# A change to a kernel

A Trainium2 kernel in raw Bass. Each change is traced through the code before it is run; then its result is given, and at the end why.

## The inputs

From the reference program:

~~~python
D_MODEL = 1024
BATCH = 1
SEQ = 1024
DEPTH = 2
N_EVEN = (DEPTH + 1) // 2
N_ODD = DEPTH // 2
DN_ALPHA = (2.0 * DEPTH) ** 0.25
DN_BETA = (8.0 * DEPTH) ** -0.25
RNN_WIDTH = D_MODEL // 2
RNN_HEADS = 8
RNN_HEAD_DIM = RNN_WIDTH // RNN_HEADS
CONV_WIDTH = 4
RG_C = 8.0
MLA_HEADS = 8
MLA_NOPE = 64
MLA_ROPE = 32
MLA_V = 64
MLA_Q_RANK = D_MODEL // 4
MLA_KV_RANK = D_MODEL // 8
MLA_WIDTH = MLA_HEADS * MLA_V
ROPE_THETA = 10000.0
Q_BLOCK = 128
AB_WIDTH = RNN_WIDTH + MLA_WIDTH
AB_IN = RNN_WIDTH + AB_WIDTH + MLA_Q_RANK + MLA_KV_RANK + MLA_ROPE
SSD_INNER = 2 * D_MODEL
SSD_HEAD_DIM = 64
SSD_HEADS = SSD_INNER // SSD_HEAD_DIM
SSD_GROUPS = 4
SSD_STATE = 128
SSD_CHUNK = 128
SSD_CONV_DIM = SSD_INNER + 2 * SSD_GROUPS * SSD_STATE
SSD_IN = SSD_INNER + SSD_CONV_DIM + SSD_HEADS
DEPTH_2 = 1
MIX_WIDTH = D_MODEL
ATTN_WIDTH = MIX_WIDTH // 2
SSM_WIDTH = MIX_WIDTH - ATTN_WIDTH
HEAD_DIM = 64
N_HEADS = ATTN_WIDTH // HEAD_DIM
BLOCK = 128
SSM_GROUP = 16
D_FF = 2816
def setup_inputs(seed=0):
    out = dict(first_inputs(seed))
    for name, value in second_inputs(seed + 1).items():
        if name != "x":
            out[name + "_2"] = value
    return out
def setup_inputs(seed=0):
    import zlib
    import numpy as np
    out = dict(_drawn_inputs(seed))
    spreads = {}
    factors = {'ab_conv_b': 2.693,
     'ab_gate_a_b': 8.0,
     'ab_gate_x_b': 8.0,
     'mla_q_norm': 8.0,
     'mla_kv_norm': 8.0,
     'ssd_conv_b': 4.148,
     'a_re_2': 200.0,
     'b_glu_2': 23.167,
     'ffn2_post_g_2': 3.542,
     'a_im_2': 33.296,
     'log_dt_2': 37.944,
     'b_re_2': 45.32,
     'b_im_2': 46.936,
     'c_re_2': 45.472,
     'c_im_2': 46.256}
    for name, (base, spread) in spreads.items():
        noise = np.random.default_rng([zlib.crc32(name.encode()), seed]).standard_normal(out[name].shape)
        drawn = base * np.exp(spread * noise) if base else spread * noise
        out[name] = __import__('jax').numpy.asarray(drawn.astype(out[name].dtype))
    for name, factor in factors.items():
        out[name] = (out[name] * factor).astype(out[name].dtype)
    return out
~~~

## The kernel

This version passes the check below. Parts that the changes do not touch are left out, as marked.

~~~python
from contextlib import ExitStack
import numpy as np
import concourse.bass as bass
from concourse import mybir
ACT = mybir.ActivationFunctionType
ALU = mybir.AluOpType
AX = mybir.AxisListType
F32 = mybir.dt.float32
F32R = mybir.dt.float32r
BF16 = mybir.dt.bfloat16
I32 = mybir.dt.int32
S = 1024
# ... lines 13 to 29 left out
class Queue:
# ... lines 31 to 52 left out
    def count(self):
        self.value, n = {}, 0
        for i, (_, signals) in enumerate(self.items):
# ... lines 56 to 83 left out
class Bank:
    def __init__(self, ap, index):
        self.ap = ap
        self.index = index
        self.free = []
# ... lines 89 to 92 left out
        self.free = free
# ... lines 94 to 96 left out
def flat(*tokens):
    out = []
    for t in tokens:
        if t is None:
            continue
        if isinstance(t, list):
            out += flat(*t)
        else:
            out.append(t)
    return out
def op(method):
    return lambda *a, **k: lambda e: method(e, *a, **k)
tt = op(lambda e, *a, **k: e.tensor_tensor(*a, **k))
# ... lines 110 to 155 left out
class Program:
    def __init__(self, nc, ctx, io, plan, kept):
# ... lines 158 to 163 left out
        self.PE, self.DV, self.AC, self.PO, self.SP, self.AD = (
            Queue(self.semaphore(n)) for n in ("pe", "dve", "act", "pool", "sp", "actdma"))
        ps = self.keep("ps", lambda: ctx.enter_context(nc.psum_tensor("ps", [128, 4096], F32)))
        self.ps = ps
        self.bank = [Bank(ps[:, 512 * i:512 * (i + 1)], i) for i in range(8)]
        self.page = [[] for _ in range(WORK_KB)]
        self.XH = self.at("XH", [128, 8, S], F32R, X_AT)
        self.XL = self.at("XL", [128, 8, S], F32R, X_AT + 32 * 1024)
        self.xready = [[[] for _ in range(8)] for _ in range(2)]
        self.xfree = [[[] for _ in range(8)] for _ in range(2)]
# ... lines 174 to 199 left out
    def take(self, name, shape, dt, kb):
        n = 1
        for s in shape[1:]:
            n *= s
        t = self.at(name, shape, dt, WORK_AT + kb * 1024)
        pages = range(kb, kb - (-n * (2 if dt == BF16 else 4) // 1024))
        assert pages[-1] < WORK_KB, (name, kb)
        free = []
        for p in pages:
            assert self.page[p] is not None, (name, p)
            free += [t for t in self.page[p] if t not in free]
            self.page[p] = None
        return Buf(t, pages, free)
# ... lines 213 to 218 left out
    def load(self):
        n = self.loaded
        s = n % NRAW
        name, _ = self.plan[n]
        free = self.split_done[n - NRAW] if n >= NRAW else None
        self.rawsem[s].dma(self.SP, self.raw[s][:, :, :].rearrange("p a b -> p (a b)"), self.io["units"][self.row[name]], free)
        self.loaded += 1
    def split(self, n):
# ... lines 227 to 230 left out
        free = self.unit_done[n - NSPLIT] if n >= NSPLIT else None
        if gain is None:
            th = self.AC(act(hi[:, :, :], raw[:, :, :], ACT.Copy), came, free)
            tl = self.DV(tt(lo[:, :, :], raw[:, :, :], hi[:, :, :].bitcast(F32), ALU.subtract), came, free, th)
        elif gain[1] == 1:
            g = self.col(gain[0])
            th = self.AC(act(hi[:, :, :], raw[:, :, :], ACT.Copy, scale=g), came, free, self.cols_ready)
            tl = self.DV(stt(lo[:, :, :], raw[:, :, :], g, hi[:, :, :].bitcast(F32), ALU.mult, ALU.subtract), came, free, th, self.cols_ready)
        elif gain[1] == 2:
            th, tl = [], []
            for k in range(2):
                g = self.col(gain[0] + k)
                half = slice(4 * k, 4 * (k + 1))
                th.append(self.AC(act(hi[:, half, :], raw[:, half, :], ACT.Copy, scale=g), came, free, self.cols_ready))
                tl = self.DV(stt(lo[:, half, :], raw[:, half, :], g, hi[:, half, :].bitcast(F32), ALU.mult, ALU.subtract), came, free, th[k], self.cols_ready)
            th = th[-1]
        else:
            ths = []
            for k in range(8):
                g = self.col(gain[0] + k)
                ths.append(self.AC(act(hi[:, k, :], raw[:, k, :], ACT.Copy, scale=g), came, free, self.cols_ready))
# ... lines 252 to 257 left out
    def pump(self):
        while len(self.units) < len(self.plan) and (len(self.units) < NSPLIT or len(self.unit_done) > len(self.units) - NSPLIT):
            while self.loaded < min(len(self.plan), len(self.units) + NRAW):
                self.load()
            self.split(len(self.units))
        while self.loaded < min(len(self.plan), len(self.units) + NRAW):
            self.load()
# ... lines 265 to 272 left out
    def done(self, token):
        self.unit_done.append(token)
# ... lines 275 to 282 left out
        PE = self.PE
        PE(mm(out, wh, xh, start=start, stop=False), *after)
        PE(mm(out, wh, xl, start=False, stop=False))
        return PE(mm(out, wl, xh, start=False, stop=stop))
# ... lines 287 to 319 left out
        io, DV, PO = self.io, self.DV, self.PO
# ... lines 321 to 326 left out
        t1 = DV(copy(self.mask_b[:, :], self.first_mask[:, :]), tm)
        t2 = DV(copy(self.ident_b[:, :], self.ident[:, :]), self.ident_ready)
# ... lines 329 to 356 left out
    def sum_state(self):
        return {"acc": self.acc_idle.pop(0), "n": 0, "ready": []}
# ... lines 359 to 361 left out
    def rstd(self, state, n, eps, bank, out, after_out, tok=None, after_tok=()):
        PE, DV, AC = self.PE, self.DV, self.AC
# ... lines 364 to 373 left out
        b.free = [t]
        t = DV(ts(y.bitcast(I32), v.bitcast(I32), -0.5, 1597463007.0, op0=ALU.mult, op1=ALU.add), t)
        for _ in range(3):
# ... lines 377 to 382 left out
        for _ in range(self.rate):
# ... lines 384 to 389 left out
        tc = AC(act(out, b.ap, ACT.Copy), tp, *after_out)
        b.free = [tc]
        return (tc, ttok) if tok is not None else tc
    def new_x(self, h, k, x, ready, square, bias=None):
        cut = slice(HALF * h, HALF * (h + 1))
        hi, lo = self.XH[:, k, cut], self.XL[:, k, cut]
        if bias is None:
            th = self.AC(act(hi, x, ACT.Copy), self.xfree[h][k], ready)
# ... lines 398 to 409 left out
        out, before = [], None
# ... lines 411 to 456 left out
    def tick(self, n=1):
        for _ in range(n * self.rate):
# ... lines 459 to 465 left out
    def layernorm(self, h, v, vready, total, g, b, bank, square, done):
        PE, DV, AC = self.PE, self.DV, self.AC
        rb = self.rb[h]
        ps = bank()
        tp = PE(mm(ps.ap, self.ones[:, :], self.acc[total["acc"]][:, :], start=True, stop=True), ps.free, total["ready"], self.ones_ready)
        self.sum_taken(total, tp)
        tm = AC(act(rb[:, :], ps.ap, ACT.Copy, scale=-1.0 / D), tp, self.rb_free[h])
        ps.free = [tm]
# ... lines 474 to 493 left out
        if sq:
            for _ in range(2 * self.rate):
# ... lines 496 to 506 left out
    def post_norm(self, h, y, ready, n, gain, bank, square, done, last=False):
        DV = self.DV
# ... lines 509 to 521 left out
        if last:
            out = []
            for k in range(8):
                a, t2, _ = tile(k)
# ... lines 526 to 531 left out
        if sq:
            for _ in range(2 * self.rate):
# ... lines 534 to 540 left out
    def project(self, unit, h, bank, M=128):
# ... lines 542 to 546 left out
    def half_tile(self, unit, h, bank, part, M=128):
# ... lines 548 to 553 left out
        DV, AC = self.DV, self.AC
# ... lines 555 to 579 left out
        t1 = DV(fill(csq[0:64, :], scale), csq.free)
# ... lines 581 to 585 left out
        DV = self.DV
# ... lines 587 to 596 left out
    def ab_columns(self):
        DV, AC = self.DV, self.AC
        d = self.dcols
        c, _ = self.columns["gate_a_b"]
        t = DV(ts(d[:, 0:8], self.cols[:, c:c + 8], 0.5, None, op0=ALU.mult), self.cols_ready)
        self.half_bias = [t]
        c, _ = self.columns["lam"]
        lam = self.cols[:, c:c + 4]
        neg, ex, z, z2, sp = d[:, 8:12], d[:, 12:16], d[:, 16:20], d[:, 20:24], d[:, 24:28]
        t1 = DV(ts(neg, lam, -1.0, None, op0=ALU.mult), self.cols_ready)
# ... lines 607 to 613 left out
    def ab_layer(self, square):
        PE, DV, AC, PO, SP, io = self.PE, self.DV, self.AC, self.PO, self.SP, self.io
# ... lines 616 to 631 left out
        for h in range(2):
# ... lines 633 to 635 left out
            tkv[h] = AC(act(ckv[:, cut], bank.ap, ACT.Copy), tp, ckv.free)
# ... lines 637 to 647 left out
        for h in range(2):
# ... lines 649 to 658 left out
            t5 = AC(act(krh[64:128, cut], s[64:128, :], ACT.Copy), t3, t4, krh.free)
# ... lines 660 to 670 left out
        for j in range(2):
            unit = self.unit(("ab", f"cq{j}"))
            for h in range(2):
# ... lines 674 to 676 left out
                tq[h][j] = AC(act(cq[:, j, cut], bank.ap, ACT.Copy), tp, cq.free)
# ... lines 678 to 697 left out
        for hd in range(8):
            qh, ql = out_[hd % 2]
            free = [(stage_sem[2 * (hd % 2)], stage_sem[2 * (hd % 2)].n), (stage_sem[2 * (hd % 2) + 1], stage_sem[2 * (hd % 2) + 1].n)] if hd >= 2 else flat(qh.free, ql.free, kr_saved if hd == 0 else None)
            parts = []
            for h in range(2):
                bank = self.next_bank(gemm)
                cut = slice(HALF * h, HALF * (h + 1))
                for j, u in enumerate((u0, u1)):
                    tp = self.mm3(bank.ap, u.hi[:, hd, :], u.lo[:, hd, :], cqh[:, j, cut], cql[:, j, cut], j == 0, j == 1,
# ... lines 707 to 710 left out
                t2 = AC(act(qh[:, cut], q[:, :], ACT.Copy), t1, free)
# ... lines 712 to 714 left out
            for j, b in enumerate((qh, ql)):
                saved.append(stage_sem[2 * (hd % 2) + j].dma(SP, io["s_q"][hd, j], b[:, :], parts))
# ... lines 717 to 724 left out
        for j in range(4):
# ... lines 726 to 728 left out
            for h in range(2):
# ... lines 730 to 732 left out
                t2 = AC(act(kh[:, cut], bank.ap, ACT.Copy), tp, free)
# ... lines 734 to 741 left out
        for i in range(8):
# ... lines 743 to 750 left out
            t2 = AC(act(v[:, :, 0:64], src, ACT.Copy), tp, free)
# ... lines 752 to 767 left out
    def latent(self, h, tiles, square, n, rb, ready):
# ... lines 769 to 771 left out
        for src, j, hi, lo in tiles:
# ... lines 773 to 776 left out
            t2 = self.AC(act(hh, s, ACT.Copy), t1, hi.free)
# ... lines 778 to 780 left out
    def rnn_in(self, i, xr, gemm):
        unit = self.unit(("ab", f"r{i}"))
        pad = self.PO(fill(xr[:, 0:3], 0.0), xr.free)
        out = [pad]
        for h in range(2):
            bank = self.next_bank(gemm)
            tp = self.project(unit, h, bank)
            t = self.AC(act(xr[:, 3 + HALF * h:3 + HALF * (h + 1)], bank.ap, ACT.Copy), tp, xr.free)
            bank.free = [t]
            out.append(t)
        self.done(tp)
        return out
    def rglru(self, xr, xr_ready, gemm):
        PE, DV, AC, SP = self.PE, self.DV, self.AC, self.SP
        d = self.dcols
        gates = self.ring(4, 5, 6)
        gh, gl = self.take("gth", [128, 8, 128], F32R, 77), self.take("gtl", [128, 8, 128], F32R, 81)
        unit = self.unit(("gates", 0))
        t = DV(copy(gh[:, :, :], unit.hi[:, :, :].bitcast(F32)), unit.ready, gh.free)
        t = tg = DV(copy(gl[:, :, :], unit.lo[:, :, :].bitcast(F32)), unit.ready, gl.free)
        self.done(t)
        gens = []
        for g in range(2):
            b = {n: self.take(f"{n}{g}", [128, S], F32R if n in ("xch", "xcl") else F32, 18 + 28 * g + 4 * i)
                 for i, n in enumerate(("xc", "xch", "xcl", "ta", "ti", "a", "z"))}
            b["y_sem"] = self.dmasem(f"yr{g}")
            gens.append(b)
        saved = []
        conv = [None] * 4
        free = [None, None]
        for i in range(4):
            b, x = gens[i % 2], xr[i % 2]
            xc, xch, xcl, ta, ti, a, z = (b[n] for n in ("xc", "xch", "xcl", "ta", "ti", "a", "z"))
            if i < 2:
                old = flat(*[b[n].free for n in ("xc", "xch", "xcl", "ta", "ti", "a", "z")])
            else:
                old = flat(free[i % 2])
            t = DV(ts(xc[:, :], x[:, 0:S], self.column("conv_w", i), self.column("conv_b", i), op0=ALU.mult, op1=ALU.add), xr_ready[i], old, self.cols_ready)
            for k in range(1, 4):
                t = DV(stt(xc[:, :], x[:, k:k + S], self.column("conv_w", 4 * k + i), xc[:, :], ALU.mult, ALU.add), t)
            conv[i] = t
            x.free = [t]
            t1 = AC(act(xch[:, :], xc[:, :], ACT.Copy), t, old)
            t2 = DV(tt(xcl[:, :], xc[:, :], xch[:, :].bitcast(F32), ALU.subtract), t1, old)
            if i + 2 < 4:
                xr_ready[i + 2] = self.rnn_in(i + 2, xr[i % 2], gemm)
            tz = []
            for w, dst in enumerate((ta, ti)):
                for h in range(2):
                    bank = self.next_bank(gates)
                    cut = slice(HALF * h, HALF * (h + 1))
                    tp = self.mm3(bank.ap, gh[:, 2 * i + w, :], gl[:, 2 * i + w, :], xch[:, cut], xcl[:, cut], True, True, bank.free, tg, t1, t2)
                    t = AC(act(dst[:, cut], bank.ap, ACT.Tanh, scale=0.5, bias=d[:, 4 * w + i:4 * w + i + 1]), tp, old, self.half_bias)
                    bank.free = [t]
                    tz.append(t)
            A, B = d[:, 28 + i:29 + i], d[:, 32 + i:33 + i]
            t_a = AC(act(a[:, :], ta[:, :], ACT.Exp, scale=A, bias=A), tz, self.decay_ready, old)
            t_T = AC(act(ta[:, :], ta[:, :], ACT.Tanh, scale=B, bias=B), t_a)
            t_z = AC(act(z[:, :], a[:, :], ACT.Square), t_a, old)
            t_z = DV(stt(z[:, :], z[:, :], 1.0, ta[:, :], ALU.add, ALU.mult), t_z, t_T)
            t_i = DV(stt(ti[:, :], ti[:, :], 1.0, xc[:, :], ALU.add, ALU.mult), tz)
            t_z = AC(act(z[:, :], z[:, :], ACT.Sqrt, scale=0.25, bias=self.tiny[:, 0:1]), t_z, self.tiny_ready)
            t_u = DV(tt(ti[:, :], ti[:, :], z[:, :], ALU.mult), t_i, t_z)
            t_h = DV(scan(ta[:, :], a[:, :], ti[:, :], 0.0, ALU.mult, ALU.add), t_u, t_a, t_z)
            unit = self.unit(("ab", f"g{i}"))
            for h in range(2):
                bank = self.next_bank(gemm)
                cut = slice(HALF * h, HALF * (h + 1))
                tp = self.project(unit, h, bank)
                t = AC(act(z[:, cut], bank.ap, ACT.Tanh, scale=0.5), tp, t_u)
                t = DV(stt(xc[:, cut], z[:, cut], 1.0, bank.ap, ALU.add, ALU.mult), t, t_i)
                bank.free = [t]
                t = DV(stt(a[:, cut], xc[:, cut], 0.5, ta[:, cut], ALU.mult, ALU.mult), t, t_h)
            self.done(tp)
            ty = b["y_sem"].dma(SP, self.io["s_y"][128 * i:128 * (i + 1), :], a[:, :], t)
            self.y_saved[i] = ty
            free[i % 2] = flat(ty, t)
        for g in range(2):
            for n in ("xc", "xch", "xcl", "ta", "ti", "a", "z"):
                self.give(gens[g][n], free[g])
        for i in range(2):
# ... lines 862 to 874 stand in the diff
        seq = [(hd, m) for hd in range(8) for m in range(4)]
        ops = {0: load(0), 1: load(1)}
        pfree = [flat(Pb.free)] * 8
        ptfree = [flat(pth[i].free, ptl[i].free) for i in range(NPT)]
# ... lines 879 to 884 stand in the diff
            hd, m = seq[n]
            o = ops[hd]
            tab = table(hd)
            i = 2 * m + w
            nk = 128 * (i + 1)
            slot = 2 * (n % 4) + w
            b0 = sbank[w][0]
            banks = [self.bank[b] for b in sbank[w][:(nk + 511) // 512]]
            for c in range(0, nk, 512):
                width = min(512, nk - c)
                dst = self.ps[:, 512 * b0 + c:512 * b0 + c + width]
                pp = passes(o, slice(128 * i, 128 * (i + 1)), slice(c, c + width))
                for x, (l, r) in enumerate(pp):
                    tp = PE(mm(dst, l, r, start=x == 0, stop=x == len(pp) - 1), banks[c // 512].free, o["ready"])
            s = stat[:, slot:slot + 1]
            t = DV(ttr(P[i], self.ps[:, 512 * b0:512 * b0 + nk], tab[0][:, S - nk:S], scale=1.0, scalar=3.0e38, op0=ALU.add, op1=ALU.min, accum_out=s),
                   tp, pfree[i], tab[1])
            tab[2].append(t)
            for b in banks:
                b.free = [t]
            def exp():
                te = AC(act(P[i], P[i], ACT.Exp, scale=-1.0, bias=s, accum_out=stat[:, 8 + slot:9 + slot]), t)
                def normalise():
                    t = DV(recip(stat[:, 16 + slot:17 + slot], stat[:, 8 + slot:9 + slot]), te)
                    ready.setdefault(n, []).append(DV(ts(P[i], P[i], stat[:, 16 + slot:17 + slot], None, op0=ALU.mult), t))
                later.append(normalise)
            later.append(exp)
        def flush():
            now, later[:] = list(later), []
            for f in now:
                f()
# ... lines 916 to 922 stand in the diff
                    src = self.zero[:, :] if kt > i else P[i][:, 128 * kt:128 * (kt + 1)]
                    t = PE(tr(bank.ap[:, 256 * kb + 128 * w:256 * kb + 128 * (w + 1)], src, self.ident[:, :]),
                           bank.free, ready[n], self.ident_ready, self.zero_ready)
            ptile = bank.ap.rearrange("p (a b) -> p a b", a=2)
            th = AC(act(pth[s][:, :, :], ptile, ACT.Copy), t, ptfree[s])
            tl = DV(tt(ptl[s][:, :, :], ptile, pth[s][:, :, :].bitcast(F32), ALU.subtract), th, ptfree[s])
            bank.free = [tl]
            if g == m:
                pfree[2 * m] = pfree[2 * m + 1] = [t]
            return [th, tl]
        def values(k, tok):
# ... lines 934 to 941 stand in the diff
                PE(mm(out, v, pth[s][:, kb, :], start=kt == 0, stop=False), bank.free if kt == 0 else None, tok, o["ready"])
                tp = PE(mm(out, v, ptl[s][:, kb, :], start=False, stop=kt == 2 * m + 1))
            ptfree[s] = [tp]
            if g < m:
                return
            if m == 3:
                o["release"](tp)
                if hd + 2 < 8:
                    ops[hd + 2] = load(hd + 2)
# ... lines 951 to 958 stand in the diff
                    yfree[m // 2] = finish(hd // 2, m // 2, yb, t2)
            add()
        groups = [(n, g) for n in range(len(seq)) for g in range(seq[n][1] + 1)]
        for n in range(2):
            for w in range(2):
                scores(n, w)
            flush()
        flush()
        token = {}
        for k, (n, g) in enumerate(groups):
            m = seq[n][1]
            token[k] = turn(k)
            flush()
            if n + 2 < len(seq):
                if g == 0:
# ... lines 974 to 984 stand in the diff
            self.give(ptl[i], ptfree[i])
        for i in range(2):
            self.give(otmp[i], otfree[i])
        self.give(yb, *yfree)
    def mla(self, saved):
        PE, DV, AC, SP, io = self.PE, self.DV, self.AC, self.SP, self.io
        mask = self.take("mla_mask", [128, S], F32, 40)
        mask_ready = self.dmasem("mask").dma(SP, mask[:, :], io["mask"], mask.free)
        gens = []
        for g in range(2):
            b = {n: self.take(f"mla_{n}{g}", [128, S], F32R, 20 * g + 4 * i) for i, n in enumerate(("qh", "ql", "kh", "kl"))}
            b["v"] = self.take(f"mla_v{g}", [128, 8, 128], F32R, 20 * g + 16)
            b["sem"] = [self.dmasem(f"mla{g}{i}") for i in range(7)]
            b["rope"] = [b["sem"][5 + i].dma(SP, b[n][64:128, :], io["s_kr"][i], saved, b[n].free) for i, n in enumerate(("kh", "kl"))]
            b["free"] = flat(*[b[n].free for n in ("qh", "ql", "kh", "kl", "v")])
            gens.append(b)
        def load(hd):
            b = gens[hd % 2]
            o = {"v": b["v"], "qh": b["qh"], "ql": b["ql"], "kh": b["kh"], "kl": b["kl"]}
            r = []
            for i, n in enumerate(("qh", "ql")):
                r.append(b["sem"][i].dma(SP, b[n][:, :], io["s_q"][hd, i], saved, b["free"]))
            for i, n in enumerate(("kh", "kl")):
                r.append(b["sem"][2 + i].dma(SP, b[n][0:64, :], io["s_k"][i, hd], saved, b["free"]))
            r.append(b["sem"][4].dma(SP, b["v"][:, :, :], io["s_v"][hd].rearrange("(a p) c -> p a c", p=128), saved, b["free"]))
            o["ready"] = r + b["rope"]
            def release(t):
                b["free"] = flat(t)
            o["release"] = release
            return o
        def passes(o, q, k):
            return [(o["qh"][:, q], o["kh"][:, k]), (o["qh"][:, q], o["kl"][:, k]), (o["ql"][:, q], o["kh"][:, k])]
        mask_used = []
        s = self.take("gate_s", [128, S], F32, 80)
        state = {"s_ready": [[], []], "s_free": [flat(s.free), flat(s.free)], "unit": None}
        def filler(n):
            if n % 8 not in (0, 4):
                return
            h = (n % 8) // 4
            bank = self.bank[(n + 1) % 2]
            if h == 0:
                state["unit"] = self.unit(("ab", f"g{4 + n // 8}"))
            tp = self.project(state["unit"], h, bank)
            cut = slice(HALF * h, HALF * (h + 1))
            t = AC(act(s[:, cut], bank.ap, ACT.Tanh, scale=0.5), tp, state["s_free"][h])
            t = DV(stt(s[:, cut], s[:, cut], 1.0, bank.ap, ALU.add, ALU.mult), t)
            bank.free = [t]
            state["s_ready"][h] = [t]
            if h == 1:
                self.done(tp)
        ysem = [self.dmasem(f"ymla{h}") for h in range(2)]
        def finish(pair, h, yb, t):
            cut = slice(HALF * h, HALF * (h + 1))
            t = DV(stt(yb[:, cut], s[:, cut], 0.5, yb[:, cut], ALU.mult, ALU.mult), t, state["s_ready"][h])
            state["s_free"][h] = [t]
            ty = ysem[h].dma(SP, io["s_y"][512 + 128 * pair:512 + 128 * (pair + 1), cut], yb[:, cut], t)
            self.y_saved[4 + pair] = flat(self.y_saved[4 + pair], ty)
            return [ty]
        self.attention(load, passes, lambda hd: (mask, mask_ready, mask_used), "ymla", filler, finish)
        self.give(mask, mask_used[-1:])
        self.give(s, *state["s_free"])
        for b in gens:
            for n in ("qh", "ql", "kh", "kl", "v"):
                self.give(b[n], b["free"])
    def ab_out(self, square):
        PE, DV, AC, SP, io = self.PE, self.DV, self.AC, self.SP, self.io
        y = [self.take(f"y{h}", [128, 8, HALF], F32, 16 * h) for h in range(2)]
        yl = [self.at(f"yl{h}", [128, 8, HALF], F32R, WORK_AT + 16384 * h) for h in range(2)]
        yh = [self.take(f"yh{h}", [128, 8, HALF], F32R, 32 + 16 * h) for h in range(2)]
        gemm = self.ring(0, 1, 2, 3)
        ready = [[None] * 8 for _ in range(2)]
        for h in range(2):
            for k in range(8):
                t = self.dmasem(f"y{8 * h + k}").dma(SP, y[h][:, k, :], io["s_y"][128 * k:128 * (k + 1), HALF * h:HALF * (h + 1)], self.y_saved[k], y[h].free)
                t1 = AC(act(yh[h][:, k, :], y[h][:, k, :], ACT.Copy), t, yh[h].free)
                t2 = DV(tt(yl[h][:, k, :], y[h][:, k, :], yh[h][:, k, :].bitcast(F32), ALU.subtract), t1)
                ready[h][k] = [t1, t2]
        self.output(("about", None), 8, yh, yl, ready, y, ("ab_g", "ab_b"), square, 64)
    def output(self, names, K, yh, yl, ready, place, ln, square, v_at):
        PE, DV = self.PE, self.DV
# ... lines 1065 to 1068 left out
        for h in range(2):
# ... lines 1070 to 1093 left out
            buf = v0 if h == 0 else place[0]
            self.start_beside(h, square, self.layernorm(h, v, vready, total, ln[0], ln[1], self.norm_bank, square, lambda out, buf=buf: self.give(buf, out)))
        for b in place[1:]:
# ... lines 1097 to 1099 left out
    def ffn(self, f, square, final):
        PE, DV, AC = self.PE, self.DV, self.AC
# ... lines 1102 to 1113 left out
        def into(banks, i, h):
# ... lines 1115 to 1131 left out
            th = AC(act(hi, g, ACT.Copy), t, hfree[slot][h])
# ... lines 1133 to 1155 left out
        def down(b, halves, closing):
            at, n = starts[b], blocks[b]
            units = [self.unit((f"down{f}", i)) for i in range(at, at + n)]
            for h in halves:
# ... lines 1160 to 1168 left out
                for e in range(8):
# ... lines 1170 to 1182 left out
                    if b == 0:
                        t = AC(act(a, bank.ap, ACT.Copy), tp, acc[h].free)
# ... lines 1185 to 1241 left out
        DV = self.DV
        both = lambda v: v.unsqueeze(1).to_broadcast([v.shape[0], 2] + list(v.shape[1:]))
        part = lambda v, i: v[:, i]
        t1 = DV(tt(tmp[0], a, both(b[0]), ALU.mult), *after)
        t2 = DV(tt(tmp[1], a, both(b[1]), ALU.mult), *after)
# ... lines 1247 to 1250 left out
        DV = self.DV
# ... lines 1252 to 1261 left out
    def paced(self, gen, n):
        while True:
            for _ in range(n):
# ... lines 1265 to 1267 left out
    def s5_setup(self):
        PE, DV, AC, SP, io = self.PE, self.DV, self.AC, self.SP, self.io
# ... lines 1270 to 1283 left out
        t1 = AC(act(ezr, zr, ACT.Exp), tr_, w)
        t_r8 = AC(act(r8, zr, ACT.Exp, scale=8.0), tr_, w)
        t2 = AC(act(th, zr, ACT.Tanh, scale=0.5), tr_, w)
# ... lines 1287 to 1324 left out
        for sl in range(4):
# ... lines 1326 to 1346 left out
            for i in range(2):
# ... lines 1348 to 1350 left out
                b.free = [AC(act(pst[i][:, :], b.ap, ACT.Copy), tp, pst[i].free)]
# ... lines 1352 to 1368 left out
            for a in range(2):
# ... lines 1370 to 1375 left out
                t1 = AC(act(kst[:, :, :], b.ap[0:16, :].rearrange("p (g x) -> p g x", g=4), ACT.Copy), tp, t_k)
# ... lines 1377 to 1388 left out
        t1 = DV(copy(w2[:, 0], ur), t_u, wp.free, t_fi)
        t2 = DV(ts(w2[:, 1], ui, -1.0, None, op0=ALU.mult), t_v, t_fi)
# ... lines 1391 to 1421 left out
    def mixer(self, square):
        PE, DV, AC, SP, io = self.PE, self.DV, self.AC, self.SP, self.io
# ... lines 1424 to 1438 left out
        def qk(e, halves):
            nonlocal count
            unit = self.unit(("mix", e), (gain, 8))
            for h in halves:
# ... lines 1443 to 1453 left out
                t1 = AC(act(hi[s][:, :], tmp[s][:, :], ACT.Copy), t, sfree[s])
# ... lines 1455 to 1472 left out
        for i in range(8):
# ... lines 1474 to 1490 left out
            t1 = AC(act(v[:, :, 0:64], src, ACT.Copy, scale=r), tp, free, self.rb_ready[h])
# ... lines 1492 to 1495 left out
        for _ in range(4):
# ... lines 1497 to 1514 left out
    def s5_in(self, gain, gemm):
        PE, DV, AC = self.PE, self.DV, self.AC
        U = self.s5_U = self.take("s5U", [128, 32, 8, 16], F32, 48)
        rc = self.s5_small[:, 26, 0:8]
        bank = self.norm_bank()
# ... lines 1520 to 1524 left out
        bank.free = [t_rc]
# ... lines 1526 to 1530 left out
        for j in range(8):
# ... lines 1532 to 1536 left out
            t = AC(act(U[:, :, j, :], bank.ap.rearrange("p (g c) -> p g c", g=32), ACT.Copy, scale=rc[:, j:j + 1]), tp, U.free, t_rc)
            bank.free = [t]
            t_u.append(t)
        for _ in range(4):
            self.done(tp)
        return t_u
    def s5_states(self, t_u):
        PE, DV, AC, SP, io = self.PE, self.DV, self.AC, self.SP, self.io
# ... lines 1545 to 1549 left out
        X = self.take("s5X", [128, 2, 4, 128], F32, 12)
# ... lines 1551 to 1568 left out
        for g0 in range(0, 32, 4):
# ... lines 1570 to 1572 left out
            t = AC(act(UT[:, g0:g0 + 4, :], b.ap.rearrange("p (g c) -> p g c", g=4), ACT.Copy), tp, UT.free)
# ... lines 1574 to 1578 left out
        Y = self.take("s5Y", [128, 8, 4, 2, 16], F32, 60)
        r8, t_r8 = self.r8
        vf = flat(*[b.free for b in v])
        xfree, yfree = X.free, Y.free
# ... lines 1583 to 1586 left out
        def outputs(sl):
            nonlocal t_o, xfree, yfree
            t_y = []
            for a in range(2):
# ... lines 1591 to 1598 left out
                t = AC(act(dst, b.ap.rearrange("p (q i c) -> p q i c", q=4, i=8), ACT.Gelu_apprx_tanh), tp, yfree)
# ... lines 1600 to 1606 left out
            for i0 in range(0, 8, 4):
# ... lines 1608 to 1611 left out
                t = AC(act(dst, b.ap.rearrange("p (i c) -> p i c", i=4), ACT.Copy), tp, yT.free)
# ... lines 1613 to 1615 left out
            yfree = [tp]
        before = iter(())
# ... lines 1618 to 1659 left out
        self.give(Y, yfree)
    def s5_out(self, gemm):
        DV, AC, SP, io = self.DV, self.AC, self.SP, self.io
        yT = self.s5_yT
        yh = self.take("s5yh", [128, 4, S], F32R, 32)
        yl = self.take("s5yl", [128, 4, S], F32R, 48)
        t_h = []
        for ct in range(4):
            t1 = AC(act(yh[:, ct, :], yT[:, ct, :], ACT.Copy), self.t_yT, yh.free)
            t2 = DV(tt(yl[:, ct, :], yT[:, ct, :], yh[:, ct, :].bitcast(F32), ALU.subtract), t1, yl.free)
            t_h.append([t1, t2])
        gt = [self.take(f"s5gt{i}", [128, S], F32, 64 + 4 * i) for i in range(2)]
        gsem = [self.dmasem(f"s5gt{i}") for i in range(2)]
        unit = None
        for e in range(4):
            if e % 2 == 0:
                unit = self.unit(("glu", e // 2))
            g = gt[e % 2]
            free = [(gsem[e % 2], gsem[e % 2].n)] if e >= 2 else g.free
            for h in range(2):
                bank = self.next_bank(gemm)
                cut = slice(HALF * h, HALF * (h + 1))
                for k in range(4):
                    w = 2 * k + e % 2
                    tp = self.mm3(bank.ap, unit.hi[:, w, :], unit.lo[:, w, :], yh[:, k, cut], yl[:, k, cut], k == 0, k == 3, bank.free, unit.ready, t_h[k])
                t = AC(act(g[:, cut], bank.ap, ACT.Tanh, scale=0.5, bias=self.column("b_glu", e)), tp, free, self.half_glu)
                bank.free = [t]
                t = DV(ts(g[:, cut], g[:, cut], 0.5, 0.5, op0=ALU.mult, op1=ALU.add), t)
                t = DV(tt(g[:, cut], g[:, cut], yT[:, e, cut], ALU.mult), t)
            if e % 2 == 1:
                self.done(tp)
            self.y_saved[4 + e] = gsem[e % 2].dma(SP, io["s_my"][512 + 128 * e:512 + 128 * (e + 1), :], g[:, :], t)
        self.give(yT, t)
        self.give(yh, tp)
        self.give(yl, tp)
        for i in range(2):
            self.give(gt[i], (gsem[i], gsem[i].n))
    def dilated_begin(self, saved):
        SP, io = self.SP, self.io
        tsem = [self.dmasem(f"dtab{i}") for i in range(2)]
        gens, tables = [], {}
        def place(g):
            b = {n: self.take(f"dil_{n}{g}", [128, S], F32R, 16 * g + 4 * i) for i, n in enumerate(("q", "kh", "kl"))}
            b["v"] = self.take(f"dil_v{g}", [128, 8, 128], F32R, 16 * g + 12)
            b["table"] = self.take(f"dtab{g}", [128, S], F32, [80, 36][g])
            b["sem"] = [self.dmasem(f"dil{g}{i}") for i in range(7)]
            b["free"] = flat(*[b[n].free for n in ("q", "kh", "kl", "v")])
            b["tab"] = flat(b["table"].free)
            gens.append(b)
        def load(hd):
            if hd == 0 and 0 in first:
                return first.pop(0)
            if hd < 2:
                place(hd)
            b = gens[hd % 2]
            o = {"v": b["v"], "q": b["q"], "kh": b["kh"], "kl": b["kl"]}
            r = []
            lo, hi = slice(0, 64), slice(64, 128)
            for i, (n, rows, src) in enumerate((("q", lo, io["s_mq"][0, hd]), ("q", hi, io["s_mq"][1, hd]),
                                                ("kh", lo, io["s_mk"][0, hd]), ("kh", hi, io["s_mk"][0, hd]),
                                                ("kl", lo, io["s_mk"][1, hd]), ("kl", hi, io["s_mk"][1, hd]))):
                r.append(b["sem"][i].dma(SP, b[n][rows, :], src, saved, b["free"]))
            t = tsem[hd % 2].dma(SP, b["table"][:, :], io["dmask"][hd], b["tab"])
            r.append(b["sem"][6].dma(SP, b["v"][:, :, :], io["s_mv"][hd].rearrange("(a p) c -> p a c", p=128), saved, b["free"]))
            o["ready"] = r
            used = []
            tables[hd] = (b["table"], t, used)
            def release(t):
                b["free"] = flat(t)
                b["tab"] = used[-1:]
            o["release"] = release
            return o
        first = {}
        first[0] = load(0)
        return load, gens, tables
    def dilated(self, begun):
        SP, io = self.SP, self.io
        load, gens, tables = begun
        def passes(o, q, k):
            return [(o["q"][:, q], o["kh"][:, k]), (o["q"][:, q], o["kl"][:, k])]
        ysem = [self.dmasem(f"ydil{h}") for h in range(2)]
        def finish(pair, h, yb, t):
            cut = slice(HALF * h, HALF * (h + 1))
# ... lines 1743 to 1749 stand in the diff
            self.give(b["table"], b["tab"])
    def mix_out(self, square):
        PE, DV, AC, SP, io = self.PE, self.DV, self.AC, self.SP, self.io
        y = [self.take(f"my{h}", [128, 8, HALF], F32, 16 * h) for h in range(2)]
        yl = [self.at(f"myl{h}", [128, 8, HALF], F32R, WORK_AT + 16384 * h) for h in range(2)]
        yh = [self.take(f"myh{h}", [128, 8, HALF], F32R, 32 + 16 * h) for h in range(2)]
        v0 = self.take("mixv0", [128, 8, HALF], F32, 64)
        ready = [[None] * 8 for _ in range(2)]
        for h in range(2):
            for k in range(8):
                t = self.dmasem(f"y{8 * h + k}").dma(SP, y[h][:, k, :], io["s_my"][128 * k:128 * (k + 1), HALF * h:HALF * (h + 1)], self.y_saved[k], y[h].free)
                t1 = AC(act(yh[h][:, k, :], y[h][:, k, :], ACT.Copy), t, yh[h].free)
                t2 = DV(tt(yl[h][:, k, :], y[h][:, k, :], yh[h][:, k, :].bitcast(F32), ALU.subtract), t1)
                ready[h][k] = [t1, t2]
        gemm = self.ring(0, 1, 2, 3)
        last = None
        for h in range(2):
            v, vfree = (v0.t, v0.free) if h == 0 else (self.at("mixv1", [128, 8, HALF], F32, WORK_AT), flat(last))
            sums = self.sum_state()
            vready = []
            for e in range(8):
                unit = self.unit(("mixout", e))
                bank = self.next_bank(gemm)
                for k in range(8):
                    tp = self.mm3(bank.ap, unit.hi[:, k, :], unit.lo[:, k, :], yh[h][:, k, :], yl[h][:, k, :], k == 0, k == 7,
                                  bank.free, unit.ready, ready[h][k])
                    if k % 4 == 3:
                        self.tick()
                t = AC(act(v[:, e, :], bank.ap, ACT.Copy), tp, vfree)
                bank.free = [t]
                self.done(tp)
                vready.append(flat(t, self.add_square(v[:, e, :], sums, t)))
            last = tp
            self.drain_beside()
            buf = v0 if h == 0 else y[0]
            self.start_beside(h, square, self.post_norm(h, lambda k, v=v: v[:, k, :], vready, sums, self.gain_at["mixpost"], self.norm_bank, square,
                                              lambda out, buf=buf: self.give(buf, out)))
        self.give(y[1], last)
        for b in yh:
            self.give(b, last)
    def ssd_layer(self, square, follow):
        PE, DV, AC, PO, SP, io = self.PE, self.DV, self.AC, self.PO, self.SP, self.io
        css = [self.take(f"css{i}", [96, HALF], BF16, 16 + i) for i in range(2)]
        tok = [self.take(f"tok{i}", [128, 6, 128], F32, 18 + 3 * i) for i in range(2)]
        zt = self.take("zt", [128, HALF], F32, 24)
        Bb = self.take("Bb", [128, HALF], F32, 26)
        Cb = [self.take(f"Cb{i}", [128, HALF], F32, 28 + 2 * i) for i in range(2)]
        BT, GT = self.take("BT", [128, HALF], F32, 32), self.take("GT", [128, HALF], F32, 34)
        xs = [self.take(f"xs{i}", [128, HALF], F32, 36 + 2 * i) for i in range(2)]
        pads = self.take("pads", [128, 2, HALF + 4], F32, 40)
        xf, xw = self.take("xf", [128, HALF], F32, 45), self.take("xw", [128, HALF], F32, 47)
        M = [self.take(f"M{i}", [128, HALF], F32, 49 + 2 * i) for i in range(2)]
        prev = self.take("prev", [128, HALF], F32, 53)
        E = self.take("E", [128, HALF], F32, 55)
        misc = self.take("ssd_misc", [128, 256], F32, 57)
        sto = self.take("ssd_sto", [128, 4, 128], F32, 58)
        y = self.take("ssd_y", [128, 4, HALF], F32, 60)
        yh = self.take("ssd_yh", [128, 4, HALF], F32R, 68)
        yl = self.take("ssd_yl", [128, 4, HALF], F32R, 76)
        pad = [pads[:, i, :] for i in range(2)]
        carry = misc[:, 0:72].rearrange("p (a b) -> p a b", b=3)
        hw = self.take_small("sconv_half", [128, 120])
        ea = misc[:, 72:104]
        pick = self.at("pick", [96, 32], BF16, WORK_AT + 57 * 1024 + 4 * 104)
        alog = misc[:, 120:152]
        c0 = self.columns["sconv_w"][0]
        t_pick = DV(copy(pick[:, :], self.sel[:, :]), self.sel_ready, misc.free)
        t_hw = DV(ts(hw[:, :], self.cols[:, c0:c0 + 120], 0.5, None, op0=ALU.mult), self.cols_ready)
        t = DV(fill(misc[:, 0:72], 0.0), misc.free)
        carry_ready = [t] * 24
        t_alog = self.dmasem("alog").dma(SP, alog, io["alog"], misc.free)
        t_ea = AC(act(ea, alog, ACT.Exp), t_alog)
        tri, tri_ready = self.tri, self.tri_ready
        gemm = self.ring(0, 1, 2)
        work = self.ring(3, 4)
        yd, st, yo = self.bank[5], self.bank[6], self.bank[7]
        next_work = lambda: self.next_bank(work)
        self.norm_bank_fn = next_work
        F = {n: flat(b.free) for n, b in (("B", Bb), ("C0", Cb[0]), ("C1", Cb[1]), ("BT", BT), ("GT", GT), ("xs0", xs[0]), ("xs1", xs[1]),
                                          ("pad0", pads), ("pad1", pads), ("xf", xf), ("xw", xw), ("M0", M[0]), ("M1", M[1]),
# ... lines 1830 to 1850 left out
        def steps(h):
# ... lines 1852 to 1865 left out
            t = tr_ = AC(act(raw, wb.ap[:, 0:128], ACT.Copy), tp, free)
# ... lines 1867 to 1901 left out
        def conv(o, out, free, hold):
# ... lines 1903 to 1909 left out
            t2 = AC(act(p[:, 3:3 + HALF], o.bank.ap, ACT.Copy), o.tp, F[f"pad{i}"])
# ... lines 1911 to 1929 left out
        def group_products(tb, C, tc):
# ... lines 1931 to 1933 left out
            t1 = AC(act(BT[:, :], wb.ap, ACT.Copy), tp, F["BT"])
# ... lines 1935 to 1940 left out
            t2 = AC(act(GT[:, :], wb.ap, ACT.Copy), tp, F["GT"])
# ... lines 1942 to 1998 left out
        def period(h, g, j, extras, pre=()):
# ... lines 2000 to 2005 left out
            step = lambda: next(pre.pop(0), None) if pre else None
# ... lines 2007 to 2031 left out
            t_xf = AC(act(xf[:, :], wb.ap, ACT.Copy), tp, F["xf"])
# ... lines 2033 to 2040 left out
            for r in range(2):
                hd = 2 * q + r
                wb = next_work()
                PE(mm(wb.ap, pick[:, hd:hd + 1].to_broadcast([96, 128]), cs[:, :], start=True, stop=False), wb.free, t_cs, t_pick)
                tp = PE(mm(wb.ap, self.ident_b[:, :], self.mask_b[:, :].unsqueeze(1).to_broadcast([128, 4, 128]), start=False, stop=True), self.mask_ready)
                for c in range(4):
                    t = AC(act(M[r][:, 128 * c:128 * (c + 1)], wb.ap[:, 128 * c:128 * (c + 1)], ACT.Exp, bias=s["ncs"][0][:, 32 * c + hd:32 * c + hd + 1]),
# ... lines 2048 to 2056 left out
            for _ in range(3):
# ... lines 2058 to 2104 left out
            extra = extras.pop(0) if extras else None
# ... lines 2106 to 2131 left out
            while extras:
                extra = extras.pop(0)
# ... lines 2134 to 2145 left out
        groups = {}
        def step_norm():
            if NORM and next(NORM[0], self.END) is self.END:
                NORM.pop(0)
        def normed(h, g, sums):
            s = groups[h, g] = {"v": groups[h, g - 1]["v"] if g else None, "h": h}
# ... lines 2152 to 2155 left out
            for j in range(5):
                now = None
                if j < 4:
                    t1 = DV(stt(y[:, j, :], y[:, j, :], self.column("ssd_norm", 4 * g + j), rb[:, :], ALU.mult, ALU.mult), t, yready[j], self.cols_ready)
                    now = j, AC(act(yh[:, j, :], y[:, j, :], ACT.Copy), t1, F["yh"])
# ... lines 2161 to 2184 left out
        def extra_out(h, g, i):
            o = Tile()
            o.h, o.g, o.i = h, g, i
            def first():
                o.s = groups[h, g]
                if g:
                    o.s["v"] = groups[h, g - 1]["v"]
# ... lines 2192 to 2215 left out
        for h in range(2):
            for g in range(4):
# ... lines 2218 to 2228 left out
                for j in range(4):
                    extras = []
                    for w in plan[j]:
                        if w == "o" and outs and (j or outs[0][2] != before):
                            extras.append(outs.pop(0))
                        elif w != "o" and bc:
                            extras.append(bc.pop(0))
# ... lines 2236 to 2248 left out
        for first, second, _ in outs:
# ... lines 2250 to 2257 left out
        for first, second, _ in [extra_out(1, 3, i) for i in range(4)]:
# ... lines 2259 to 2291 left out
    def finish_output(self, written):
# ... lines 2293 to 2299 left out
        self.SP.wait([(s, s.n) for s in self.dmasems.values() if s.n])
STAGES = ["ab", "ssd", "f1", "mix", "f2"]
def network_kernel(nc, units, cols, x, positions, alog, ident, sel, tri, ssd_mask, mask, dmask, s5, s5d, out, stages=STAGES):
# ... lines 2303 to 2314 left out
    with ExitStack() as ctx:
# ... lines 2316 to 2323 left out
        with nc.Block() as block:
            @block.sync
            def _(e):
                p.SP.play(e)
            @block.tensor
            def _(e):
                p.PE.play(e)
            @block.vector
            def _(e):
                p.DV.play(e)
            @block.scalar
            def _(e):
                p.AC.play(e)
            @block.gpsimd
            def _(e):
# ... lines 2339 to 2459 left out
~~~

## The check

Each version is built for the chip and then run in the instruction-level simulator with its race detector on. The run must end, and the outputs must be finite and agree with the reference within bounds. A version can fail by a data race, a semaphore race, a deadlock, NaN or inf, wrong values, a read of memory that it has not written, or a refusal by the build. The simulator fills memory that was never written with NaN and refuses most reads of bytes that still belong to an earlier tile.

## Change 1, to the kernel above

~~~diff
--- before.py
+++ after.py
@@ -862,13 +862,16 @@
             self.give(xr[i], xr[i].free)
         self.give(gh, free)
         self.give(gl, free)
-    def attention(self, load, passes, table, ybuf, filler, finish):
+    def attention(self, load, passes, table, ybuf, filler, finish, deep=False):
         PE, DV, AC = self.PE, self.DV, self.AC
         Pb = self.take(f"{ybuf}P", [128, 36, 128], F32, 44)
         P = [Pb[:, i * (i + 1) // 2:(i + 1) * (i + 2) // 2, :].rearrange("p a b -> p (a b)") for i in range(8)]
-        NPT = 3
-        pth = [self.take(f"{ybuf}pth{i}", [128, 2, 256], F32R, 62 + 4 * i) for i in range(NPT)]
-        ptl = [self.take(f"{ybuf}ptl{i}", [128, 2, 256], F32R, 64 + 4 * i) for i in range(NPT)]
+        NPT = 4 if deep else 3
+        lag = 2 if deep else 1
+        tbank = [6, 7, 1] if deep else [6, 7]
+        place = [62, 66, 70, 32]
+        pth = [self.take(f"{ybuf}pth{i}", [128, 2, 256], F32R, place[i]) for i in range(NPT)]
+        ptl = [self.take(f"{ybuf}ptl{i}", [128, 2, 256], F32R, place[i] + 2) for i in range(NPT)]
         yb = self.take(ybuf, [128, S], F32, 74)
         otmp = [self.take(f"{ybuf}ot{i}", [64, 256], F32, 78 + i) for i in range(2)]
         stat = self.stat
@@ -879,6 +882,9 @@
         otfree = [b.free for b in otmp]
         yfree = [yb.free, yb.free]
         sbank = [(2, 3), (4, 5)]
+        obank = [Bank(self.bank[0].ap, 0) for _ in range(2)]
+        for b in obank:
+            b.free = self.bank[0].free
         ready = {}
         later = []
         def scores(n, w):
@@ -916,7 +922,7 @@
         def turn(k):
             n, g = groups[k]
             m = seq[n][1]
-            bank, s = self.bank[6 + k % 2], k % NPT
+            bank, s = self.bank[tbank[k % len(tbank)]], k % NPT
             for kb in range(2):
                 for w in range(2):
                     i, kt = 2 * m + w, 2 * g + kb
@@ -934,8 +940,8 @@
             n, g = groups[k]
             hd, m = seq[n]
             o, s = ops[hd], k % NPT
-            bank = self.bank[n % 2]
-            out = bank.ap[:, 0:256]
+            bank, o0 = (obank[n % 2], 256 * (n % 2)) if deep else (self.bank[n % 2], 0)
+            out = bank.ap[:, o0:o0 + 256]
             for kb in range(2):
                 kt = 2 * g + kb
                 v = o["v"][:, kt, :]
@@ -951,8 +957,8 @@
             ot = otmp[n % 2]
             r0 = 64 * (hd % 2)
             def add():
-                t1 = AC(act(ot[:, :], bank.ap[64:128, 0:256], ACT.Copy), tp, otfree[n % 2])
-                t2 = DV(tt(yb[r0:r0 + 64, 256 * m:256 * (m + 1)], bank.ap[0:64, 0:256], ot[:, :], ALU.add), t1, yfree[m // 2])
+                t1 = AC(act(ot[:, :], bank.ap[64:128, o0:o0 + 256], ACT.Copy), tp, otfree[n % 2])
+                t2 = DV(tt(yb[r0:r0 + 64, 256 * m:256 * (m + 1)], bank.ap[0:64, o0:o0 + 256], ot[:, :], ALU.add), t1, yfree[m // 2])
                 bank.free = [t2]
                 otfree[n % 2] = [t2]
                 if m % 2 == 1 and hd % 2 == 1:
@@ -974,11 +980,14 @@
                     scores(n + 2, 0)
                 if g == min(1, m):
                     scores(n + 2, 1)
-            if k:
-                values(k - 1, token.pop(k - 1))
+            if k >= lag:
+                values(k - lag, token.pop(k - lag))
             if g == min(1, m):
                 filler(n)
-        values(len(groups) - 1, token.pop(len(groups) - 1))
+        for k in range(len(groups) - lag, len(groups)):
+            values(k, token.pop(k))
+        if deep:
+            self.bank[0].free = flat(obank[0].free, obank[1].free)
         self.give(Pb, *pfree)
         for i in range(NPT):
             self.give(pth[i], ptfree[i])
@@ -1743,7 +1752,7 @@
             ty = ysem[h].dma(SP, io["s_my"][128 * pair:128 * (pair + 1), cut], yb[:, cut], t)
             self.y_saved[pair] = flat(self.y_saved[pair] if h else None, ty)
             return [ty]
-        self.attention(load, passes, lambda hd: tables[hd], "ydil", lambda n: None, finish)
+        self.attention(load, passes, lambda hd: tables[hd], "ydil", lambda n: None, finish, deep=True)
         for b in gens:
             for n in ("q", "kh", "kl", "v"):
                 self.give(b[n], b["free"])
~~~

### Trace

1. Hunks in order.
- `attention` gains `deep=False`. With deep, `NPT` becomes 4, `lag` 2 and `tbank` [6, 7, 1]. The fourth pth/ptl pair goes at KB 32 and 34.
- `obank` is two `Bank` objects over bank 0, both seeded with `self.bank[0].free`.
- `turn` picks its bank from `tbank`.
- `values` writes columns `o0:o0+256` of bank 0 in deep mode, with `o0 = 256 * (n % 2)`.
- `add` reads the same columns.
- The driver calls `values(k - lag)`, then a tail loop, then merges bank 0's free list.
- Only `dilated` passes `deep=True`. `mla` keeps lag 1, banks 0/1 and places 62, 66, 70, the old numbers.

2. Space. pth and ptl are [128,2,256] at 4 bytes, 2048 bytes or 2 pages each. The fourth pair covers pages 32 to 35. In `dilated_begin`, generation 1 covers 16 to 31 and its table covers 36 to 39. `Pb` covers 44 to 61, the first three pairs 62 to 73, yb 74 to 77, otmp 78 and 79, and table 0 80 to 83. There is no overlap among these. `s5yh` held 32 to 47 and is released by `self.give(yh, tp)`. `Pb` at 44 already needs that release before `attention`. The mixer's other buffers and call order are in lines left out, so nothing more is claimed about pages 32 to 35.

3. Slots. `turn(k)` writes slot k%4 and waits on `ptfree[s]`. Turn 4 reuses slot 0. `values(0)` runs in iteration 2 and sets `ptfree[0] = [tp]`, before turn 4 is issued. Turn 5 needs `values(1)`, issued in iteration 3. In general values(k-4) is issued in iteration k-2. The token exists when it is captured, so the ring is sound.

4. Transpose banks. Turn 0 uses bank 6, turn 1 bank 7, turn 2 bank 1 and turn 3 bank 6. Each waits on `bank.free`, and turn 3's is tl of turn 0. The deep filler is `lambda n: None`, and `values` no longer touches bank 1. Bank 1's earlier users are covered by `self.bank[1].free`, since `turn` uses the ordinary object. Scores stay on banks 2 to 5. All transposes into a bank precede th, and tl waits on th. This closes.

5. Loads under lag 2. `ops[hd + 2]` is created by values of the last group of a head. If that group is k0, it runs in iteration k0+2. The next head's m=0 takes k0+1, m=1 takes k0+2 and k0+3, and m=2 starts at k0+4. `scores(n + 2, 0)` for head hd+2 runs there, so `ops` is filled in time. The table was last used by scores issued before that release, and `used[-1:]` holds the token. No build-time KeyError and no cycle appears.

6. Accumulation bits. Does the `start` flag of item n+1 disturb item n, now in the same bank? The Trainium skill's PSUM page says `first_mm` clears bits over the whole 2 KiB bank for the written quadrants, but not data. Values calls run in k order, so item n's last matmul (`kt == 2 * m + 1`) is issued before item n+1's first. PE matmuls complete in order. Group n is finished, its data stays and nothing more is added to it. The sums are right in this respect.

7. Reads of bank 0 against the next writes. Groups are k=0: (n0,g0); k=1,2: n1; k=3,4,5: n2.
- Iteration 2: `values(0)` writes ps columns 0:256 on 128 partitions. Then `add` issues the AC read `bank.ap[64:128, o0:o0 + 256]` after tp, and the DV read of `bank.ap[0:64, ...]` after t1. It sets `obank[0].free = [t2]`.
- Iteration 3: turn(3), flush, scores(4,0), then `values(1)` for n=1. Its first matmul writes columns 256:512 of bank 0, partitions 0 to 127, waiting on `obank[1].free`, tok of turn 1 and `o["ready"]`.
- `obank[1].free` is still bank 0's list from before attention. It does not hold t2 or t1 of item 0.

8. Does another wait order them? Tok 1 is th/tl of turn 1, issued in iteration 1, earlier than `add` on both AC and DV. The PE stream between the two values calls has turn 3, waiting on tl of turn 0 and `ready[2]`. `scores(2, ·)` were issued in iteration 0 and exp was flushed in iteration 1. The normalise was flushed in iteration 2, ahead of `values(0)` in that iteration. So `ready[2]` precedes the add on DV. scores(4,0) waits on bank 2, freed by a `ttr` issued no later than iteration 1. None of these follows t1 or t2 of the add.

9. Middle trip. Take item 3 (k=6..9) and item 4 (k=10). `values(9)` and its add are issued in iteration 11, `values(10)` in iteration 12. Tok 10 comes from iteration 10. Turn 12 waits on tl of turn 9 and on `ready[5]`, whose scores were issued by iteration 7. scores(7,1) waits on a `ttr` of scores(6,1), from iteration 10. Again nothing waits for the add of item 3. The last trip, items 30 and 31, has the same gap: `values` of 31's first group waits on `obank[1]`, released by item 29's add, while item 30's add reads `obank[0]`.

10. Is the overlap harmful, the columns being disjoint? The PSUM page states that TensorE writing and ScalarE or VectorE reading one bank × quadrant at once raises `PSUM_COLLISION`, disjoint columns included. The PE write covers all four quadrants, the AC read quadrants 2 and 3, and the DV read quadrants 0 and 1. Before the change `self.bank[n % 2]` put adjacent items in different banks. Two Bank objects over one physical bank drop the ordering between adjacent items. This finding stands.

11. Tail. With lag 2 the tail runs the last two groups. `pop(k)` finds tokens, since only k-lag were popped. The merge at the end covers both halves for later users of bank 0. No fault here.

12. Weighing. Slots, loads, transposes and values are consistent, and the arithmetic should be unharmed. The one fault is the unordered PE write into bank 0 beside AC and DV reads of the same bank and quadrants, present from item 1 of `dilated`. The forecast is a PSUM bank conflict reported as a race. The remaining doubt is whether the detector works per bank or per byte, and whether the intervening PE work separates the accesses in time.

Verdict before the run: it fails with a data race (chance of passing: 27 in 100).

### Result

The version failed with a data race.

~~~text
PsumBankConflict: PSUM bank conflict (core 0): PE WRITE(ps) and the earlier DVE READ(ps) both use PSUM bank 0, partitions 0-31, and nothing orders them: the earlier instruction is DVE instruction #3707 and engine PE is only synchronized with DVE instructions through #3704.
Prior Instruction I-26374 : DVE TensorTensor wait:S[s_act]>=1634 out=[dt.float32@ydil_258_set:[[1024, 64], [1, 256]]] in=[dt.float32@ps_set:[[4096, 64], [1, 256]], dt.float32@ydilot0_259_set:[[256, 64], [1, 256]]] op=AluOpType.add  update:S[s_dve]++1
Current Instruction I-13977 :  PE Matmult wait:S[s_act]>=1632 out=[dt.float32@ps_set+256:[[4096, 128], [1, 256]]] in=[dt.float32r@ydilpth1_251_set:[[512, 128], [1, 256]], dt.float32r@dil_v0_243_set:[[1024, 128], [1, 128]]] start_tensor_calc=True stop_tensor_calc=False tile_size=(128, 128) tile_position=(0, 0) 
~~~

## Trying a fix

Steps 7 and 10 found it. `ps_set+256` with `ydilpth1` is item 1's first matmul, holding PE's wait `s_act>=1632`; the earlier DVE add reads item 0's `ydilot0` in bank 0. PE knows DVE only through #3704, not #3707. One free list must serve both halves.

~~~diff
--- before.py
+++ after.py
@@ -941,5 +941,5 @@
             hd, m = seq[n]
             o, s = ops[hd], k % NPT
-            bank, o0 = (obank[n % 2], 256 * (n % 2)) if deep else (self.bank[n % 2], 0)
+            bank, o0 = (obank[0], 256 * (n % 2)) if deep else (self.bank[n % 2], 0)
             out = bank.ap[:, o0:o0 + 256]
             for kb in range(2):
~~~

Each item's first matmul now waits on t2 of the preceding item's add, and t2 follows the ScalarE read, so both reads of bank 0 precede the write. The add is issued before the next `values`, so no wait points forward and no cycle arises. Lag, four slots and three transpose banks stay. The final merge keeps one old list beside the last t2, which is harmless. The remaining risk is a fault in left-out lines. Chance of passing: 90 in 100.

The patched version passed the check.

The run confirms that one shared free list orders the matmuls behind the add; nothing was run on a chip. The patch cures the fault. It gives up overlap between one item's add and the next item's `values`; `obank[1]` and its entry in the final merge are now surplus. Three wordings need correcting. "One free list must serve both halves": a first matmul that waited on both lists would be ordered as well. "reads item 0's `ydilot0` in bank 0": the add reads both, but `ydilot0` is an `otmp` tile taken in SBUF. "Each item's first matmul": item 0 waits on bank 0's earlier list.

## Why change 1 failed

The deciding rule is on the Trainium skill's PSUM page, and the check enforces it: two engines must be ordered per bank × quadrant, even at disjoint columns. Before the change, adjacent items used different banks, and each bank's own list ordered item n+2 behind item n.

A chip would be harmed when the accesses overlap: the page gives `PSUM_COLLISION` and mostly wrong read data (not run).

The trace in hindsight. The forecast was right. Steps 7 and 8 decided it: "`obank[1].free` is still bank 0's list from before attention", and no other wait covers item 0's add. Step 10 supplied the bank × quadrant rule.

The message settles step 12's doubt: the check goes by bank and quadrant and asks for ordering, so disjoint columns, and intervening PE work that does not wait for the add, do not help. Step 2 left earlier owners of pages 32 to 35 to unseen lines. The patched version keeps the fourth slot, lag 2 and the transpose banks, so those pass in the simulator.

To carry over. When a change packs two PSUM tiles into halves of one bank, check that any two engines that touch the bank in a shared quadrant are ordered, whichever half each uses; here, that the matmul writing one half waits for the ScalarE and VectorE reads of the other. Separate free lists over one bank do not give that order by themselves.
